# A change to a kernel

A Trainium2 kernel in raw Bass. Each change is traced through the code before it is run; then its result is given, and at the end why.

## The inputs

From the reference program:

~~~python
D_MODEL = 1024
BATCH = 1
SEQ = 256
DEPTH = 2
N_MIXERS = 2
N_META = 16
N_HEADS = 16
QK_NOPE_DIM = 64
QK_ROPE_DIM = 32
QK_HEAD_DIM = QK_NOPE_DIM + QK_ROPE_DIM
V_HEAD_DIM = 64
Q_LORA_RANK = 384
KV_LORA_RANK = 256
ROPE_THETA = 10000.0
Q_BLOCK = 128
POOL_WINDOWS = (2, 4, 8, 16)
N_POOL_GROUPS = len(POOL_WINDOWS)
POOL_GROUP_DIM = D_MODEL // N_POOL_GROUPS
D_FF = 2816
CONV_WIDTH = 3
NORM_EPS = 1e-6
N_MLA_LAYERS = len(range(0, DEPTH, N_MIXERS))
N_POOL_LAYERS = DEPTH - N_MLA_LAYERS
DEPTH_2 = 1
GLA_HEADS = 4
GLA_DK = 64
GLA_DV = 128
GLA_QK_DIM = GLA_HEADS * GLA_DK
GLA_V_DIM = GLA_HEADS * GLA_DV
GATE_RANK = 16
GATE_NORMALIZER = 16.0
CHUNK = 64
CONV_DIM = 512
IN_SPLITS = (GLA_QK_DIM, GLA_QK_DIM, GLA_V_DIM, GLA_V_DIM, GATE_RANK, CONV_DIM, CONV_DIM, CONV_DIM)
IN_DIM = sum(IN_SPLITS)
MIX_DIM = GLA_V_DIM + CONV_DIM
FFN_HIDDEN = int(math.ceil(8 * D_MODEL / 3 / 256) * 256)
PLE_DIM = 256
_drawn_inputs = setup_inputs
def setup_inputs(seed=0):
    out = dict(first_inputs(seed))
    for name, value in second_inputs(seed + 1).items():
        if name != "x":
            out[name + "_2"] = value
    return out
def setup_inputs(seed=0):
    import zlib
    import numpy as np
    out = dict(_drawn_inputs(seed))
    spreads = {}
    factors = {'ffn_conv_b': 4.541, 'b_gate_2': 7.221, 'gn_g_2': 7.096, 'ln2_g_2': 3.187, 'ln3_g_2': 8.0}
    for name, (base, spread) in spreads.items():
        noise = np.random.default_rng([zlib.crc32(name.encode()), seed]).standard_normal(out[name].shape)
        drawn = base * np.exp(spread * noise) if base else spread * noise
        out[name] = __import__('jax').numpy.asarray(drawn.astype(out[name].dtype))
    for name, factor in factors.items():
        out[name] = (out[name] * factor).astype(out[name].dtype)
    return out
~~~

## The kernel

This version passes the check below. Parts that the changes do not touch are left out, as marked.

~~~python
from contextlib import ExitStack
import numpy as np
import concourse.bass as bass
from concourse import mybir
F32 = mybir.dt.float32
F32R = mybir.dt.float32r
I32 = mybir.dt.int32
ALU = mybir.AluOpType
ACT = mybir.ActivationFunctionType
AX = mybir.AxisListType.X
LOOPED = ("e", "fpost0", "fpost1")
P = 128
D = 1024
DC = D // P
META, SEQ = 16, 256
T1 = META + SEQ
# ... lines 17 to 19 left out
NH, NOPE, ROPE, VD = 16, 64, 32, 64
QR, KVR = 384, 256
QC, KC = QR // P, KVR // P
# ... lines 23 to 29 left out
EPS = 1e-6
WINDOWS = (2, 4, 8, 16)
GH, GDK, GDV = 4, 64, 128
FAR, DIAGONAL = 7, 8
LEVEL_ORDER = [DIAGONAL] + list(range(8))
FIRST_LEVEL = LEVEL_ORDER[0]
LEVEL_BEFORE = {b: a for a, b in zip(LEVEL_ORDER, LEVEL_ORDER[1:])}
# ... lines 37 to 43 stand in the diff
    for name, n in names:
        PCOLS[name] = at
        at += n
    return at
NPAR = _place([("mix_pre0", 8), ("mix_pre1", 8), ("mix_post0", 8), ("mix_post1", 8),
# ... lines 49 to 52 left out
               ("b_gate", 2), ("conv2", 12), ("gn", 1)])
# ... lines 54 to 67 left out
FIRST_UNIT, FIRST_BLOCK, UNITS, BLOCKS = {}, {}, [], []
# ... lines 69 to 77 left out
for _i, _x in enumerate(BLOCKS):
# ... lines 79 to 81 left out
class Steps:
    def __init__(self, engine, sem, marks):
        self.engine, self.sem, self.marks = engine, sem, marks
# ... lines 85 to 92 left out
    def step(self, name=None):
        self.n += 1
        if name is not None:
            self.marks[name] = (self.engine, self.n, self.label if self.i is not None else None)
        return self.sem, 1
    def now(self):
        return self.sem, self.n if self.i is None else self.i * self.stride + self.n
def program(nc, dram, marks, final):
    ctx = ExitStack()
    with ctx:
        def sb(name, shape, dt=F32, stack=None):
            return (stack or ctx).enter_context(nc.sbuf_tensor(name, shape, dt))
# ... lines 105 to 107 left out
        def done(name, i=None):
            engine, n, loop = marks.get(name, ("scalar", 1, None))
            stride = marks.get(("stride", engine, loop), 1)
            if final and name not in marks:
                raise KeyError(name)
            if isinstance(i, tuple):
                i, n = i[0], n - i[1] * stride
            return step_sems[engine], n if i is None else i * stride + n
# ... lines 116 to 129 left out
        ident = sb("ident", [P, P])
        ones = sb("ones", [P, P])
        h = sb("h", [P, DC, T1])
        m = sb("m", [P, DC, T1])
        uh = sb("u_high", [P, DC, T1], F32R)
        ul = sb("u_low", [P, DC, T1], F32R)
# ... lines 136 to 149 stand in the diff
        mla = ExitStack()
        Q = sb("q_heads", [96, NH, T1], stack=mla)
        K = sb("k_heads", [96, NH, T1], stack=mla)
        V = sb("v_tokens", [96, 3, D], stack=mla)
# ... lines 154 to 171 left out
        pz = sb("pool_z", [P, 3, D], stack=pl)
# ... lines 173 to 178 left out
        eq = sb("gla_exp_pre", [P, 512])
        ek = sb("gla_exp_suf", [P, 512])
# ... lines 181 to 188 left out
        bank = [ctx.enter_context(nc.psum_tensor(f"bank{b}", [P, 512], F32)) for b in range(8)]
# ... lines 190 to 198 left out
        def _(sp):
            sp.dma_start(par[:, 0:DC], dram["par"][:, 0:DC]).then_inc(gains_in, 16)
            for p, cols in enumerate(first_pieces()):
# ... lines 202 to 208 left out
            for name, units, tiles, _, _ in STREAM:
                n0, cols, src = FIRST_UNIT[name], tiles * P, dram["w_" + name]
                if units < 8:
                    for u in range(units):
# ... lines 213 to 218 left out
                        if n == 1:
                            for dst, src_ in ((ident[:, :], dram["ident"]), (par[:, DC:NPAR], dram["par"][:, DC:NPAR]),
# ... lines 221 to 258 left out
        def _(pe):
# ... lines 260 to 276 left out
            def unit(n, T, xs, chunk_ready=None, middle=None, i=None, order=None):
                U = UNITS[n]
# ... lines 279 to 283 left out
                for at, k in enumerate(order or range(kc)):
# ... lines 285 to 288 left out
                    for b in range(nb):
                        hi, lo = weights(n, k * nb + b)
                        last = three(bank[BLOCKS[U["first"] + b]["bank"]][:, 0:T], hi, lo,
                                     xs[0][:, k, 0:T], xs[1][:, k, 0:T], at == 0, at == kc - 1)
                        if at == kc - 1:
                            last.then_inc(products, 1)
            def blocks_in_turn(n, T, operands, kc):
                U = UNITS[n]
                parts_ready(n)
                for b in range(U["blocks"]):
                    bank_free(U["first"] + b)
                    for k in range(kc):
                        hi, lo = weights(n, k * U["blocks"] + b)
                        rhi, rlo = operands(b, k)
# ... lines 303 to 322 stand in the diff
            def u_ready(name):
                def wait(c):
                    i, k = (c // 2, c % 2) if name == "e" and c < DC - 2 else (None, c)
# ... lines 326 to 328 left out
            def squares(a, n):
                return [acc[:, a, i * P:(i + 1) * P] for i in range(-(-n // P))]
            def ffn_up(l, T, sums_name):
# ... lines 332 to 334 left out
                norm_sums(sums_name, f"{sums_name} acc {DC - 2}", squares(0, T), True)
# ... lines 336 to 352 left out
            def piece_ready(k):
# ... lines 354 to 359 left out
                u_ready("a0")(k)
            unit(n, T1, (uh, ul), piece_ready)
# ... lines 362 to 368 stand in the diff
            for name in ("uqn", "uqr"):
                blocks_in_turn(FIRST_UNIT[name], T1, lambda b, k: (uh[:, k, :], ul[:, k, :]), QC)
# ... lines 371 to 375 left out
            for half in range(2):
                for t, (q0, nq) in enumerate(QT):
# ... lines 378 to 380 left out
                    for k in range(KC):
                        at = slice(k * D + half * 512, k * D + half * 512 + 512)
# ... lines 383 to 385 left out
                        last = nc.tensor.matmul(out, ul[:, QC + k, toks], wh[n % 2][:, at],
                                                start=False, stop=k == KC - 1)
                    last.then_inc(products, 1)
# ... lines 389 to 391 left out
            for s in range(-1, NH + 2):
                if s + 1 < NH:
# ... lines 394 to 397 left out
                    for out, (q0, nq) in ((X[0:96, 0:96], QT[0]), (X[0:96, 96:288], QT[1]), (Y[0:80, 0:T1], QT[2])):
                        last = nc.tensor.matmul(out, Q[:, g, q0:q0 + nq], K[:, g, 0:q0 + nq], start=True, stop=True)
                    last.then_inc(*S.step(f"scores {g}"))
                if s >= 2:
# ... lines 402 to 408 left out
                    for c, (k0, nk) in enumerate(QT):
                        last = nc.tensor.matmul(o[:, k0:T1], V[0:nk, c, g * VD:(g + 1) * VD],
                                                PT[0:nk, g % 2, PTOFF[c]:PTOFF[c] + T1 - k0],
                                                start=c == 0, stop=c == 2)
                    last.then_inc(*S.step(f"values {g}"))
                if 1 <= s <= NH:
# ... lines 415 to 420 left out
                    for out, t, c in ((bank[4][0:96, 0:96], 0, 0), (bank[4][0:96, 96:192], 1, 0),
# ... lines 422 to 425 left out
                        last = nc.tensor.transpose(out, src, ident[0:nq, 0:nq])
                    last.then_inc(*S.step(f"transposes {g}"))
# ... lines 428 to 433 left out
            norm_sums("post0", f"post0 acc {DC - 2}", squares(0, T1), True)
# ... lines 435 to 437 left out
            norm_sums("fpost0", f"fpost0 acc {DC - 2}", squares(0, T1), True)
# ... lines 439 to 442 left out
            for half in range(2):
                for t, (t0, nt_) in enumerate(TT):
                    b = first + half * len(TT) + t
                    bank_free(b)
                    for g in range(2 * half, 2 * half + 2):
                        out = bank[BLOCKS[b]["bank"]][0:nt_, (g % 2) * 256:(g % 2) * 256 + 256]
                        for k in range(2):
                            if t == 0:
                                u_ready("a1")(2 * g + k)
# ... lines 452 to 454 left out
                            last = nc.tensor.matmul(out, ul[:, 2 * g + k, toks], wh[n % 2][:, at],
                                                    start=False, stop=k == 1)
                    last.then_inc(products, 1)
                if half == 0:
                    norm_sums("a1", f"a1 acc {DC - 2}", squares(0, T1), True)
            pe.wait_ge(tables_in, 80)
            for c in range(DC):
# ... lines 462 to 465 left out
                for t, (t0, nt_) in enumerate(TT):
                    last = nc.tensor.matmul(bank[BLOCKS[b]["bank"]][:, t0:T1], pz[0:nt_, t, c * P:(c + 1) * P],
                                            wm[0:nt_, g, WIN_AT[t]:WIN_AT[t] + T1 - t0],
                                            start=t == 0, stop=t == len(TT) - 1)
                last.then_inc(products, 1)
            norm_sums("post1", f"post1 acc {DC - 2}", squares(0, T1), True)
# ... lines 472 to 474 left out
            norm_sums("fpost1", f"fpost1 acc {DC - 2}", squares(0, SEQ), True)
            norm_rows("fpost1", token_rows(R_BANK, SEQ))
            def level(l):
# ... lines 478 to 485 left out
                for half in range(2):
                    part = slice(64 * half, 64 * half + 64)
                    for pair in range(2):
                        for i in range(2):
# ... lines 490 to 493 left out
                            last = nc.tensor.matmul(bank[6 + half][:, o:o + P],
# ... lines 495 to 497 left out
                last.then_inc(*S.step(f"level {l} scores"))
# ... lines 499 to 502 left out
            norm_sums("g", f"g acc {DC - 2}", squares(0, T), True)
# ... lines 504 to 506 left out
            for pair in range(2):
                last = nc.tensor.matmul(bank[6][:, pair * SEQ:(pair + 1) * SEQ], wgu[:, pair * P:(pair + 1) * P],
                                        glr[0:16, :], start=True, stop=True)
            last.then_inc(*S.step("gate logits"))
            for v in range(2):
                n = FIRST_UNIT["gin_v"] + v
                parts_ready(n)
                for t in range(2):
# ... lines 515 to 517 left out
                    for k in range(DC):
# ... lines 519 to 521 left out
                        last = nc.tensor.matmul(out, ul[:, k, toks], wh[n % 2][:, at], start=False, stop=k == DC - 1)
                    last.then_inc(products, 1)
            def gla_out():
                pe.wait_ge(*done(f"level {LEVEL_ORDER[8]} kept 1"))
                pe.wait_ge(freed["a"], BLOCKS[FIRST_BLOCK["gin_v"] + 3]["freed"])
                for head in range(GH):
# ... lines 528 to 533 left out
                                     start=True, stop=False)
                    last = nc.tensor.matmul(o[:, at + P:at + 2 * P], gv[:, 1, ch],
                                            Sd[:, half, (pair * 2 + 1) * P:(pair * 2 + 2) * P], start=False, stop=True)
# ... lines 537 to 543 stand in the diff
            unit(FIRST_UNIT["gin_g"], T, us)
            level(LEVEL_ORDER[1])
            unit(FIRST_UNIT["gin_g"] + 1, T, us, None, lambda: level(LEVEL_ORDER[2]))
# ... lines 547 to 570 left out
            norm_sums("e", f"e acc {DC - 2}", squares(0, T), True)
# ... lines 572 to 574 left out
            norm_sums("out", f"out acc {DC - 2}", squares(0, T), True)
            norm_rows("out", token_rows(R_BANK, T))
        @block.scalar
        def _(act):
# ... lines 579 to 594 left out
            def square(name, c, src, T, sem_and_1, k=None, i=None):
# ... lines 596 to 603 left out
                nc.scalar.activation(sq[:, (c if k is None else k) % 2, 0:T], src, ACT.Square).then_inc(*sem_and_1)
            def u_high(name, c, T, t0, gain, k=None, i=None):
# ... lines 606 to 610 left out
                square(name, c, h[:, c, t0:t0 + T], T, S.step(f"{name} sq {label}"), k, i)
            def post(name, c, n, b, gain, k=None, i=None, stride=0, scale=None):
                T = SEQ if name == "fpost1" else T1
                src = bank[BLOCKS[b]["bank"]][:, 0:T]
                if scale is not None:
# ... lines 616 to 618 left out
                    nc.scalar.activation(sq[:, c % 2, 0:T1], src, ACT.Square, scale=scale)\
                        .then_inc(*S.step(f"{name} sq {c}"))
                else:
                    block_done(b, i, stride)
                    square(name, c, src, T, S.step(f"{name} sq {c if k is None else k}"), k, i)
                nc.scalar.activation(m[:, c, 0:T], src, ACT.Copy,
                                     scale=gain if scale is not None else pcol(gain, c)).then_inc(freed["a"], 1)
            def ffn_up(l, T, conv, skip=0):
# ... lines 627 to 631 left out
                def turn(j, place, before):
                    k, i = place
                    n = n0 + (j if i is None else 2 + int(k[1]))
                    U = UNITS[n]
# ... lines 636 to 658 left out
                nc.scalar.activation(warm[:, :], ident[:, 0:1], ACT.Silu).then_inc(*S.step())
# ... lines 660 to 674 left out
            nc.scalar.activation(warm[:, :], ones[:, 0:1], ACT.Copy).then_inc(*S.step())
            act.wait_ge(gains_in, 16)
            for p, cols in enumerate(first_pieces()):
# ... lines 678 to 685 left out
                for c in range(2 * p, 2 * p + 2):
                    u_high("a0", c, T1, 0, "mix_pre0")
# ... lines 688 to 691 left out
            for j in range(QC + KC):
# ... lines 693 to 696 left out
                nc.scalar.activation(sq[:, j % 2, 0:T1], m[:, j, :], ACT.Square).then_inc(*S.step(f"latent sq {j}"))
# ... lines 698 to 704 left out
            nc.scalar.activation(K[64:96, :, :], kr[64:96, :].unsqueeze(1).to_broadcast([32, NH, T1]), ACT.Copy)\
# ... lines 706 to 751 left out
            for c in range(DC):
                act.wait_ge(*done(f"a1 h {c}"))
                u_high("a1", c, T1, 0, "mix_pre1")
            act.wait_ge(*done("a1 1/rms"))
            for half in range(2):
                for t, (t0, nt_) in enumerate(TT):
                    b = FIRST_BLOCK["pool"] + half * len(TT) + t
                    block_done(b)
                    nc.scalar.activation(pz[0:nt_, t, half * 512:(half + 1) * 512], bank[BLOCKS[b]["bank"]][0:nt_, :],
                                         ACT.Copy, scale=nr[0:nt_, t:t + 1]).then_inc(freed["a"], 1)
# ... lines 762 to 779 left out
            nc.scalar.activation(ek[:, :], eq[:, :], ACT.Exp).then_inc(*S.step())
            act.wait_ge(*S.now())
            nc.scalar.activation(ek[:, :], ek[:, :], ACT.Ln, bias=1.0).then_inc(*S.step("gate log"))
            for v in range(2):
                for t in range(2):
                    b = FIRST_BLOCK["gin_v"] + 2 * v + t
                    block_done(b)
                    act.wait_ge(*done("g 1/rms"))
                    nc.scalar.activation(gv[:, t, v * 256:(v + 1) * 256], bank[BLOCKS[b]["bank"]][:, 0:256],
                                         ACT.Copy, scale=nr[:, t:t + 1]).then_inc(freed["a"], 1)
                high(n + 4 + v)
            def level_exps(l):
                B = 1 << l
                v = lambda t, side: t[:, :].rearrange("p (n s b) -> p n s b", s=2, b=B)[:, :, side, :]
                act.wait_ge(*done(f"level {l} sums"))
                nc.scalar.activation(v(eq, 1), v(pre, 1), ACT.Exp).then_inc(*S.step(f"level {l} exp q"))
                nc.scalar.activation(v(ek, 0), v(suf, 0), ACT.Exp).then_inc(*S.step(f"level {l} exp k"))
# ... lines 797 to 820 left out
            for pair in range(2):
# ... lines 822 to 824 left out
                step = S.step("gla out squares")
                nc.scalar.activation((eq, ek)[pair][:, :], src, ACT.Square).then_inc(*step)
# ... lines 827 to 865 left out
            for u in range(4):
# ... lines 867 to 873 left out
                for c in range(2 * u, 2 * u + 2):
                    act.wait_ge(*done(f"out h {c}"))
                    square("out", c, h[:, c, META:T1], T, S.step(f"out sq {c}"))
        @block.vector
        def _(dve):
# ... lines 879 to 893 left out
            def u_low(name, c, T, t0, gain, k=None, i=None):
                label = c if k is None else k
                dve.wait_ge(*done(f"{name} u high {label}", i))
# ... lines 897 to 945 stand in the diff
                dve.wait_ge(*S.now())
            def scaled(out, b, sem_and_1, T, i=None, stride=0):
                block_done(b, i, stride)
                nc.vector.tensor_tensor(out, bank[BLOCKS[b]["bank"]][:, 0:T], rows[:, 0:T], ALU.mult)\
                    .then_inc(*sem_and_1)
            def freed_wait(b, i=None):
# ... lines 952 to 958 stand in the diff
                    nc.vector.tensor_tensor(m[:, c, 0:Tm], m[:, c, 0:Tm], bank[R_BANK][:, 0:Tm], ALU.mult)\
                        .then_inc(*S.step(f"{name} normed {c}"))
                scale(0)
                for c in range(DC + 1):
                    if c == 1:
                        u_low(nxt, 0, T, t0, gain)
                    if c < DC:
                        dve.wait_ge(*done(f"{name} normed {c}"))
                        nc.vector.tensor_tensor(h[:, c, T1 - Tm:T1], h[:, c, T1 - Tm:T1], m[:, c, 0:Tm], ALU.add)\
                            .then_inc(*S.step(f"{nxt} h {c}"))
                    if c + 1 < DC:
                        scale(c + 1)
                    if c > 1:
# ... lines 972 to 978 stand in the diff
                    k, i = place
                    dve.wait_ge(*done(f"silu {l} {of[0]}", of[1]))
                    dve.wait_ge(*S.now())
                    value = cv[:, 1, 0:T] if conv else ur[:, 1, 2:2 + T]
                    nc.vector.tensor_tensor(xf[:, 0:T], cv[:, 0, 0:T], value, ALU.mult)\
# ... lines 984 to 989 left out
                def turn(j, place, before):
# ... lines 991 to 993 left out
                    dve.wait_ge(*S.now())
                    scaled(ur[:, 0, 2:2 + T_in], b, (freed["v"], 1), T_in, i, 4)
                    scaled(ur[:, 1, 2:2 + T_in], b + 1, (freed["v"], 1), T_in, i, 4)
                    if conv:
# ... lines 998 to 1001 left out
                        for tap in (1, 0):
                            for hf in range(2):
                                if tap == 1:
                                    dve.wait_ge(*done(f"tap 2 {l} {hf} {k}", i))
                                elif hf == 0:
                                    dve.wait_ge(*S.now())
                                nc.vector.scalar_tensor_tensor(
                                    cv[:, hf, 0:T], ur[:, hf, skip + tap:skip + tap + T], pcol(f"cw{l}", (tap * 2 + hf) * FC + j),
                                    cv[:, hf, 0:T], ALU.mult, ALU.add).then_inc(*S.step(f"taps {l} {hf} {k}"))
# ... lines 1011 to 1025 left out
            def ffn_down_lows(l):
                n0 = FIRST_UNIT[f"down{l}"]
                with dve.Fori(0, (DC - 2) // 2) as i:
                    for k in range(2):
# ... lines 1030 to 1035 stand in the diff
            nc.vector.memset(sq[:, :, :], 0.0).then_inc(*S.step())
            nc.vector.memset(acc[:, :, :], 0.0).then_inc(*S.step("constants"))
            for p, cols in enumerate(first_pieces()):
# ... lines 1039 to 1041 left out
                    nc.vector.tensor_tensor(wl[0][:, cols], raw[0][:, cols], wh[0][:, cols].bitcast(F32),
                                            ALU.subtract).then_inc(*signal)
                for c in range(2 * p, 2 * p + 2):
# ... lines 1045 to 1051 stand in the diff
                .then_inc(*S.step("pool gains"))
            for hf in range(2):
# ... lines 1054 to 1060 stand in the diff
                if j < QC + KC:
                    r = bank[R_BANK][:, 0:T1] if j < QC else bank[NORM_BANK][:, P:P + T1]
                    nc.vector.tensor_tensor(m[:, j, :], m[:, j, :], r, ALU.mult).then_inc(*S.step(f"latent {j}"))
                if j >= 1:
# ... lines 1065 to 1067 left out
                    nc.vector.scalar_tensor_tensor(ul[:, c, :], m[:, c, :], g, uh[:, c, :].bitcast(F32),
                                                   ALU.mult, ALU.subtract).then_inc(*S.step(f"c u low {c}"))
            b = FIRST_BLOCK["dkr"]
            dve.wait_ge(*S.now())
            for hf, dst in ((0, kr), (1, rb)):
                block_done(b + hf)
                nc.vector.tensor_tensor(dst[:, :], bank[BLOCKS[b + hf]["bank"]][:, 0:T1], ropeR[:, hf, :], ALU.mult)\
                    .then_inc(freed["v"], 1)
            freed_wait(b + 1)
            nc.vector.tensor_tensor(kr[:, :], kr[:, :], rb[:, :], ALU.add).then_inc(*S.step("k rope full"))
            low(4)
            low(5)
            for q4 in range(4):
                b = FIRST_BLOCK["uqr"] + 2 * q4
                for hf, dst in ((0, ra), (1, rb)):
                    block_done(b + hf)
                    if hf == 0:
                        dve.wait_ge(*S.now())
                    nc.vector.tensor_tensor(dst[:, :], bank[BLOCKS[b + hf]["bank"]][:, 0:T1], rope[:, hf, :], ALU.mult)\
                        .then_inc(freed["v"], 1)
                freed_wait(b + 1)
                for j in range(4):
                    part = slice(32 * j, 32 * j + 32)
                    nc.vector.tensor_tensor(Q[64:96, 4 * q4 + j, :], ra[part, :], rb[part, :], ALU.add)\
                        .then_inc(*S.step())
            low(6)
            for half in range(2):
                for t, (q0, nq) in enumerate(QT):
# ... lines 1096 to 1099 left out
                    nc.vector.tensor_copy(V[0:nq, t, half * 512:(half + 1) * 512], bank[BLOCKS[b]["bank"]][0:nq, :])\
                        .then_inc(freed["v"], 1)
            for s in range(NH + 4):
                if s == 3:
                    low(FIRST_UNIT["wo"] + 1)
                if s < NH:
# ... lines 1106 to 1108 left out
                    nc.vector.tensor_tensor(dv, dv, cmask[:, :].unsqueeze(1).to_broadcast([96, 2, 96]), ALU.add)\
                        .then_inc(*S.step())
                    nc.vector.tensor_tensor(Y[0:80, 192:T1], Y[0:80, 192:T1], cmask[0:80, 0:80], ALU.add)\
                        .then_inc(*S.step())
                    dve.wait_ge(*S.now())
                    for t, src in enumerate((X[0:96, 0:96], X[0:96, 96:288], Y[0:80, 0:T1])):
                        nc.vector.reduce_max(mx[0:QT[t][1], p, t:t + 1], src, AX).then_inc(*S.step())
                    dve.wait_ge(*S.now())
                    nc.vector.tensor_scalar(nb[:, p, :], mx[:, p, :], -SCALE, None, ALU.mult)\
# ... lines 1118 to 1126 left out
                if 1 <= s <= NH:
# ... lines 1128 to 1130 left out
                    dve.wait_ge(*S.now())
                    for t, w in enumerate((96, 192, T1)):
                        nq, at = QT[t][1], (0, 96, 288)[t]
                        step = S.step(f"probs {g}")
                        nc.vector.tensor_scalar(Pp[0:nq, p, at:at + w], Pp[0:nq, p, at:at + w], rc[0:nq, p, t:t + 1],
                                                None, ALU.mult).then_inc(*step)
# ... lines 1137 to 1141 left out
            for u in range(3):
                low(FIRST_UNIT["wo"] + u + 2)
            add_post("post0", "f0", "ffn_pre0", T1, 0, FIRST_UNIT["wo"] + 5)
# ... lines 1145 to 1157 stand in the diff
            for pair in range(2):
                block_done(b + 1 + pair)
                nc.vector.scalar_tensor_tensor(gq[:, pair * T:(pair + 1) * T], bank[BLOCKS[b + 1 + pair]["bank"]][:, 0:T],
                                               float(GDK) ** -0.5, rows[:, 0:T], ALU.mult, ALU.mult)\
# ... lines 1162 to 1167 left out
            for pair in range(2):
                nc.vector.tensor_scalar(pre[:, pair * T:(pair + 1) * T], bank[6][:, pair * T:(pair + 1) * T],
                                        pcol("b_gate", pair), None, ALU.add).then_inc(*S.step())
            dve.wait_ge(*S.now())
            nc.vector.scalar_tensor_tensor(eq[:, :], pre[:, :], -1.0, pre[:, :], ALU.mult, ALU.min)\
# ... lines 1173 to 1177 left out
            nc.vector.scalar_tensor_tensor(pre[:, :], pre[:, :], 0.0, ek[:, :], ALU.min, ALU.subtract)\
                .then_inc(*S.step())
            dve.wait_ge(*S.now())
            nc.vector.tensor_scalar(pre[:, :], pre[:, :], 1.0 / 16.0, None, ALU.mult).then_inc(*S.step("level 0 sums"))
            for v in range(2):
                low(n + 4 + v)
            def level_operands(l):
# ... lines 1185 to 1189 left out
                nc.vector.tensor_tensor(v(ql, 1), v(gq, 1), v(eq, 1), ALU.mult).then_inc(*S.step(f"level {l} q"))
                dve.wait_ge(*done(f"level {l} exp k"))
                nc.vector.tensor_tensor(v(kl, 0), v(gk, 0), v(ek, 0), ALU.mult).then_inc(*S.step(f"level {l} k"))
                if l < FAR:
                    nb_ = 2 * SEQ // (2 * B)
                    total = lambda side: v(pre, side)[:, :, B - 1:B].to_broadcast([P, nb_, B])
                    nc.vector.tensor_tensor(v(suf, 0), v(suf, 0), total(1), ALU.add).then_inc(*S.step())
                    dve.wait_ge(*S.now())
                    nc.vector.tensor_tensor(v(pre, 1), v(pre, 1), total(0), ALU.add)\
                        .then_inc(*S.step(f"level {l + 1} sums"))
            def level_kept(l):
                dve.wait_ge(*done(f"level {l} scores"))
                if l == DIAGONAL:
                    dve.wait_ge(*S.now())
                    dve.wait_ge(tables_in, 16 * 7)
                for half in range(2):
                    if l == FAR:
                        nc.vector.tensor_copy(S01[:, half, :], bank[6 + half][:, 0:2 * P]).then_inc(*S.step(f"level {l} kept {half}"))
                    else:
                        mask = lmask[:, min(l, 7), :].unsqueeze(1).to_broadcast([P, 4, P])
# ... lines 1210 to 1212 left out
                dve.wait_ge(*S.now())
            def conv_in(j):
# ... lines 1215 to 1219 left out
                nc.vector.tensor_tensor(ur[:, 0, 2:2 + T], ur[:, 0, 2:2 + T], ur[:, 1, 2:2 + T], ALU.mult)\
                    .then_inc(*S.step(f"conv in {j}"))
            def conv_y(j):
                dve.wait_ge(*done(f"conv tap 2 {j}"))
                for tap in (1, 0):
                    nc.vector.scalar_tensor_tensor(cv[:, 0, 0:T], ur[:, 0, tap:tap + T], pcol("conv2", 4 * tap + j),
                                                   cv[:, 0, 0:T], ALU.mult, ALU.add).then_inc(*S.step())
                    dve.wait_ge(*S.now())
                freed_wait(FIRST_BLOCK["gin_c"] + 3 * j + 2)
                nc.vector.tensor_tensor(xf[:, 0:T], xf[:, 0:T], cv[:, 0, 0:T], ALU.mult).then_inc(*S.step(f"conv y {j}"))
            def conv_y_low(j):
# ... lines 1231 to 1233 left out
                dve.wait_ge(*S.now())
# ... lines 1235 to 1251 left out
            for j in range(4):
# ... lines 1253 to 1256 left out
                if j == 3:
                    dve.wait_ge(*done("gn rows"))
                    for pair in range(2):
                        o = m[:, 4 + 2 * pair:6 + 2 * pair, 0:T]
                        nc.vector.tensor_tensor(o, o, bank[6 + pair][:, :].rearrange("p (a t) -> p a t", a=2), ALU.mult)\
                            .then_inc(*S.step())
                    dve.wait_ge(*done("gla gate"))
                    dve.wait_ge(*S.now())
                    for head in range(GH):
                        o = m[:, 4 + head, 0:T]
                        nc.vector.scalar_tensor_tensor(o, o, pcol("gn"), m[:, head, 0:T], ALU.mult, ALU.mult)\
# ... lines 1268 to 1275 left out
                conv_y_low(j)
                if j < 2:
                    level_kept(5 + 2 * j)
# ... lines 1279 to 1285 stand in the diff
                block_done(b, i, stride)
                nc.vector.tensor_tensor(h[:, c, META:T1], h[:, c, META:T1], bank[BLOCKS[b]["bank"]][:, 0:T], ALU.add)\
                    .then_inc(freed["v"], 1)
# ... lines 1289 to 1307 left out
                    u_low("e", 2 * i + k, T, META, "ln3", k, i)
                S.leave((DC - 2) // 2)
            for c in range(DC - 2, DC):
# ... lines 1311 to 1317 stand in the diff
                n = FIRST_UNIT["pgate"] + u
                for b in range(2):
                    scaled(cv[:, b, 0:T], FIRST_BLOCK["pgate"] + 2 * u + b, (freed["v"], 1), T)
                if u == 1:
                    low(n + 2)
                for b in range(2):
                    c = 2 * u + b
                    dve.wait_ge(*done(f"ple gate {c}"))
                    nc.vector.tensor_tensor(cv[:, b, 0:T], cv[:, b, 0:T], m[:, c, 0:T], ALU.mult).then_inc(*S.step())
                    dve.wait_ge(*S.now())
# ... lines 1328 to 1334 stand in the diff
                                               ALU.mult, ALU.mult).then_inc(*S.step(f"final {c}"))
        @block.gpsimd
        def _(pool):
# ... lines 1338 to 1343 left out
            def clear(after, T=T1):
                pool.wait_ge(*done(f"{after} sums"))
                nc.gpsimd.memset(acc[:, 0, 0:T], 0.0).then_inc(*S.step())
            def add_square(name, c, T, ready, a=0, k=None):
                label = c if k is None else k
                pool.wait_ge(*ready)
                pool.wait_ge(*S.now())
                step = S.step(f"{name} acc {label}")
                nc.gpsimd.tensor_tensor(acc[:, a, 0:T], acc[:, a, 0:T], sq[:, label % 2, 0:T], ALU.add).then_inc(*step)
# ... lines 1353 to 1359 left out
            def down(l, T):
                n0, b0, name = FIRST_UNIT[f"down{l}"], FIRST_BLOCK[f"down{l}"], f"fpost{l}"
                with pool.Fori(0, (DC - 2) // 2) as i:
                    S.enter(f"down{l}", i)
                    for k in range(2):
                        add_square(name, 2 * i + k, T, done(f"{name} sq {k}", i), k=k)
                        low(n0 + k + 2, i)
                    S.leave((DC - 2) // 2)
                for c in range(DC - 2, DC):
                    if c < DC - 1:
                        add_square(name, c, T, done(f"{name} sq {c}"))
                    low(n0 + c + 2)
            pool.wait_ge(*done("constants"))
            for c in range(DC - 1):
                add_square("a0", c, T1, done(f"a0 sq {c}"))
            low(0)
            low(1)
            clear("a0")
            low(2)
            for j in range(QC + KC):
                pool.wait_ge(*done(f"latent sq {j}"))
                pool.wait_ge(*S.now())
                step = S.step("kv squares" if j == QC + KC - 1 else f"latent acc {j}")
                a = 0 if j < QC else 1
                nc.gpsimd.tensor_tensor(acc[:, a, 0:T1], acc[:, a, 0:T1], sq[:, j % 2, 0:T1], ALU.add).then_inc(*step)
# ... lines 1385 to 1387 left out
            for u in range(4):
                for c in range(2 * u, min(2 * u + 2, DC - 1)):
                    add_square("post0", c, T1, done(f"post0 sq {c}"))
                low(FIRST_UNIT["wo"] + u + 2)
            clear("post0")
            for c in range(DC - 1):
                add_square("f0", c, T1, done(f"f0 sq {c}"))
# ... lines 1395 to 1398 left out
            for c in range(DC - 1):
                add_square("a1", c, T1, done(f"a1 sq {c}"))
            clear("a1")
            for b in range(DC - 1):
                add_square("post1", b, T1, done(f"post1 sq {b}"))
            low(FIRST_UNIT["pool"] + 2)
            clear("post1")
            for c in range(DC - 1):
                add_square("f1", c, SEQ + HISTORY, done(f"f1 sq {c}"))
# ... lines 1408 to 1412 left out
            for c in range(DC - 1):
                add_square("g", c, T, done(f"g sq {c}"))
# ... lines 1415 to 1417 left out
            for u in range(4):
                low(FIRST_UNIT["wout"] + u + 2)
                for c in range(2 * u, min(2 * u + 2, DC - 1)):
                    add_square("f2", c, T, done(f"f2 sq {c}"))
# ... lines 1422 to 1425 left out
            with pool.Fori(0, (DC - 2) // 2) as i:
                S.enter("down2", i)
                for k in range(2):
                    low(n0 + k + 2, i)
                    add_square("e", 2 * i + k, T, done(f"e sq {k}", i), k=k)
                S.leave((DC - 2) // 2)
            for c in range(DC - 2, DC):
                low(n0 + c + 2)
                if c < DC - 1:
                    add_square("e", c, T, done(f"e sq {c}"))
# ... lines 1436 to 1438 left out
            for c in range(DC - 1):
                add_square("out", c, T, done(f"out sq {c}"))
def _tiles(w, nb, order="kb"):
    kc, units = w.shape[0] // P, w.shape[1] // (nb * P)
# ... lines 1443 to 1445 left out
def _layout(x):
# ... lines 1447 to 1453 left out
    a["w_dq"] = _tiles(dqkv[:, 0:QR], 3)
    a["w_dkv"] = _tiles(dqkv[:, QR:QR + KVR], 2)
    krope = np.arange(QR + KVR, QR + KVR + ROPE)
# ... lines 1457 to 1493 left out
    par.update(q_norm=f("mla_q_norm")[0], kv_norm=f("mla_kv_norm")[0], pool_scale=f("pool_scale")[0],
               ln1=f("ln1_g_2")[0], ln2=f("ln2_g_2")[0], ln3=f("ln3_g_2")[0], lnf=f("lnf_g_2"),
               b_gate=f("b_gate_2")[0], conv2=f("conv_w_2")[0], gn=f("gn_g_2")[0])
    a["par"] = np.ascontiguousarray(np.concatenate([_columns(par[name]) for name in PCOLS], axis=1))
    a["ident"] = np.eye(P, dtype=np.float32)
    inv = (1.0 / (np.float32(10000.0) ** (np.arange(0, ROPE, 2, dtype=np.float32) / ROPE))).astype(np.float32)
# ... lines 1500 to 1532 left out
~~~

## The check

Each version is built for the chip and then run in the instruction-level simulator with its race detector on. The run must end, and the outputs must be finite and agree with the reference within bounds. A version can fail by a data race, a semaphore race, a deadlock, NaN or inf, wrong values, a read of memory that it has not written, or a refusal by the build. The simulator fills memory that was never written with NaN and refuses most reads of bytes that still belong to an earlier tile. The race detector takes semaphore waits and drains, with what follows from them, as order. Queue order serves between TensorE's matmuls and transposes, except in the row-tile case below; on another engine it does not order a compute instruction's write after an earlier compute instruction's read, whatever the distance. It also counts as data races, when nothing orders them, two engines on one PSUM bank and 32-partition quadrant, reads included; two matmuls from different row tiles of one tiling mode into one bank and quadrant; and two Pool instructions in which different Q7 cores both read or both write the same 16 partitions, the cores being counted from each operand's start partition. A wait on an engine's compute instruction covers its earlier compute instructions. Most reads of SBUF or PSUM bytes last written under another tensor's name are refused, padding included.

## Change 1, to the kernel above

~~~diff
--- before.py
+++ after.py
@@ -37,7 +37,10 @@
 SLOT = 24 * P
 NORM_BANK, R_BANK = 6, 7
 GUESS, GUESS_A, GUESS_B = 0x5F1FFFF9, 0.703952253, 2.38924456
+FACTOR = -GUESS_A * 3.0 / 8.0
 PIECES = DC // 2
+OVER_D, OVER_Q, OVER_KV, OVER_HEAD = range(4)
+MEAN_OF = (D, QR, KVR, GDV)
 PCOLS = {}
 def _place(names):
     at = 0
@@ -136,14 +139,14 @@
         acc = sb("acc", [P, 2, 3 * P])
         sq = sb("sq", [P, 2, 3 * P])
         rows = sb("r_rows", [P, T1])
-        nx = sb("norm_x", [P, 8])
-        nh = sb("norm_half", [P, 8])
         nt = sb("norm_t", [P, 8])
+        eps_w = sb("eps_weights", [P, P])
+        over = sb("mean_weights", [P, len(MEAN_OF)])
+        row_ident = sb("row_ident", [P, P])
         ny = sb("norm_y", [P, 8])
         nr = sb("norm_1_by_rms", [P, 8])
         warm = sb("warm", [P, 1])
         psg = sb("pool_gains", [P, 8])
-        diag = sb("norm_diag", [P, 8 * P])
         ur = sb("conv_in", [P, 2, 2 + T1])
         cv = sb("conv_out", [P, 2, T1])
         xf = sb("x_full", [P, T1])
@@ -303,20 +306,27 @@
                         last = three(bank[BLOCKS[U["first"] + b]["bank"]][:, 0:T], hi, lo, rhi, rlo,
                                      k == 0, k == kc - 1)
                     last.then_inc(products, 1)
-            def norm_sums(name, after, squares, last_chunk=False):
+            def norm_sums(name, after, squares, last_chunk=False, over_what=None):
+                n, sums = len(squares), bank[NORM_BANK]
+                what = over_what or [OVER_D] * n
                 pe.wait_ge(*done(after))
+                nc.tensor.matmul(sums[:, 0:n], eps_w[:, :], ones[:, 0:n], start=True, stop=False,
+                                 skip_group_check=True)
                 for c, x in enumerate(squares):
-                    last = nc.tensor.matmul(bank[NORM_BANK][:, c:c + 1], x, ones[:, 0:1], start=True, stop=True)
+                    last = nc.tensor.matmul(sums[:, c:c + 1], x, over[:, what[c]:what[c] + 1], start=False,
+                                            stop=not last_chunk and c == n - 1, skip_group_check=True)
                 if last_chunk:
                     pe.wait_ge(*done(f"{name} sq {DC - 1}"))
-                    for c in range(len(squares)):
-                        last = nc.tensor.matmul(bank[NORM_BANK][:, 8 + c:9 + c], sq[:, (DC - 1) % 2, c * P:(c + 1) * P],
-                                                ones[:, 0:1], start=True, stop=True)
+                    for c in range(n):
+                        last = nc.tensor.matmul(sums[:, c:c + 1], sq[:, (DC - 1) % 2, c * P:(c + 1) * P],
+                                                over[:, OVER_D:OVER_D + 1], start=False, stop=c == n - 1,
+                                                skip_group_check=True)
                 last.then_inc(*S.step(f"{name} sums"))
             def norm_rows(name, outs):
-                pe.wait_ge(*done(f"{name} diagonal"))
+                pe.wait_ge(*done(f"{name} inverse"))
                 for c, out in enumerate(outs):
-                    last = nc.tensor.matmul(out, ones[:, :], diag[:, c * P:c * P + out.shape[1]], start=True, stop=True)
+                    last = nc.tensor.matmul(out, ny[:, c:c + 1].to_broadcast([P, P]), row_ident[:, 0:out.shape[1]],
+                                            start=True, stop=True)
                 last.then_inc(*S.step(f"{name} rows"))
             def token_rows(b, n, at=0):
                 return [bank[b][:, at + i * P:at + min((i + 1) * P, n)] for i in range(-(-n // P))]
@@ -362,7 +372,8 @@
             norm_sums("a0", f"a0 acc {DC - 2}", squares(0, T1), True)
             unit(n + 1, T1, (uh, ul), None, lambda: norm_rows("a0", token_rows(R_BANK, T1)))
             unit(n + 2, T1, (uh, ul), None,
-                 lambda: norm_sums("c", "kv squares", squares(0, T1) + squares(1, T1)))
+                 lambda: norm_sums("c", "kv squares", squares(0, T1) + squares(1, T1),
+                                   over_what=[OVER_Q] * 3 + [OVER_KV] * 3))
             norm_rows("c", token_rows(R_BANK, T1) + token_rows(NORM_BANK, T1, P))
             for k in range(QC):
                 u_ready("c")(k)
@@ -537,7 +548,8 @@
                 last.then_inc(*S.step("gla out"))
             def gla_norm_sums():
                 norm_sums("gn", "gla out squares",
-                          [(eq, ek)[c // 4][:, (c % 4) * P:(c % 4 + 1) * P] for c in range(8)])
+                          [(eq, ek)[c // 4][:, (c % 4) * P:(c % 4 + 1) * P] for c in range(8)],
+                          over_what=[OVER_HEAD] * 8)
             def gla_norm_rows():
                 norm_rows("gn", [bank[6 + c // 4][:, (c % 4) * P:(c % 4 + 1) * P] for c in range(8)])
             level(LEVEL_ORDER[0])
@@ -897,49 +909,33 @@
                 nc.vector.scalar_tensor_tensor(ul[:, c, 0:T], h[:, c, t0:t0 + T], pcol(gain, c),
                                                uh[:, c, 0:T].bitcast(F32), ALU.mult, ALU.subtract)\
                     .then_inc(*S.step(f"{name} u low {label}"))
-            def norm(name, slices):
-                n = slices[-1][1]
-                parts = name not in ("c", "gn")
+            def norm(name, n):
                 dve.wait_ge(*done(f"{name} sums"))
-                for c0, c1, inv in slices:
-                    nc.vector.tensor_scalar(nx[:, c0:c1], bank[NORM_BANK][:, c0:c1], inv, EPS, ALU.mult, ALU.add)\
-                        .then_inc(*S.step())
-                dve.wait_ge(*S.now())
-                if parts:
-                    nc.vector.scalar_tensor_tensor(nx[:, 0:n], bank[NORM_BANK][:, 8:8 + n], slices[0][2], nx[:, 0:n],
-                                                   ALU.mult, ALU.add).then_inc(*S.step())
-                    dve.wait_ge(*S.now())
-                x, ax, t, y = nx[:, 0:n], nh[:, 0:n], nt[:, 0:n], ny[:, 0:n]
+                x, t, y = bank[NORM_BANK][:, 0:n], nt[:, 0:n], ny[:, 0:n]
                 nc.vector.tensor_scalar(t.bitcast(I32), x.bitcast(I32), 1, None, ALU.arith_shift_right)\
                     .then_inc(*S.step())
-                nc.vector.tensor_scalar(ax, x, GUESS_A * GUESS_A, None, ALU.mult).then_inc(*S.step())
                 dve.wait_ge(*S.now())
                 nc.vector.tensor_scalar(y.bitcast(I32), t.bitcast(I32), -1.0, float(GUESS), ALU.mult, ALU.add)\
                     .then_inc(*S.step())
-                def times_y(by):
-                    dve.wait_ge(*S.now())
-                    nc.vector.tensor_tensor(t, y, y, ALU.mult).then_inc(*S.step())
-                    dve.wait_ge(*S.now())
-                    nc.vector.tensor_tensor(t, t, by, ALU.mult).then_inc(*S.step())
-                    dve.wait_ge(*S.now())
-                times_y(x)
+                dve.wait_ge(*S.now())
+                nc.vector.tensor_tensor(t, y, y, ALU.mult).then_inc(*S.step())
+                dve.wait_ge(*S.now())
+                nc.vector.tensor_tensor(t, x, t, ALU.mult).then_inc(*S.step())
+                dve.wait_ge(*S.now())
                 nc.vector.scalar_tensor_tensor(y, t, -GUESS_B, y, ALU.add, ALU.mult).then_inc(*S.step())
-                times_y(ax)
+                dve.wait_ge(*S.now())
+                nc.vector.tensor_tensor(t, y, y, ALU.mult).then_inc(*S.step())
+                dve.wait_ge(*S.now())
+                nc.vector.scalar_tensor_tensor(t, x, GUESS_A * GUESS_A, t, ALU.mult, ALU.mult).then_inc(*S.step())
+                dve.wait_ge(*S.now())
                 nc.vector.scalar_tensor_tensor(t, t, -10.0 / 3.0, t, ALU.add, ALU.mult).then_inc(*S.step())
                 dve.wait_ge(*S.now())
-                nc.vector.scalar_tensor_tensor(y, t, 5.0, y, ALU.add, ALU.mult).then_inc(*S.step())
-                dve.wait_ge(*S.now())
+                nc.vector.scalar_tensor_tensor(y, t, 5.0, y, ALU.add, ALU.mult).then_inc(*S.step(f"{name} inverse"))
                 if name in ("a1", "g"):
-                    nc.vector.tensor_scalar(nr[:, 0:n], y, -GUESS_A * 3.0 / 8.0, None, ALU.mult)\
-                        .then_inc(*S.step(f"{name} 1/rms"))
-                if name == "a1":
-                    return
-                for c in range(n):
-                    step = S.step(f"{name} diagonal")
-                    nc.vector.tensor_scalar(diag[:, c * P:(c + 1) * P], ident[:, :], ny[:, c:c + 1],
-                                            -GUESS_A * 3.0 / 8.0, ALU.mult, ALU.mult).then_inc(*step)
-            def one(T, a=0):
-                return [(a, a + -(-T // P), 1.0 / D)]
+                    dve.wait_ge(*S.now())
+                    nc.vector.tensor_scalar(nr[:, 0:n], y, FACTOR, None, ALU.mult).then_inc(*S.step(f"{name} 1/rms"))
+            def tiles_of(T):
+                return -(-T // P)
             def keep_rows(name, T):
                 dve.wait_ge(*done(f"{name} rows"))
                 nc.vector.tensor_copy(rows[:, 0:T], bank[R_BANK][:, 0:T]).then_inc(*S.step())
@@ -952,7 +948,7 @@
                 dve.wait_ge(freed["v"], BLOCKS[b]["freed"] if i is None else 4 * i + BLOCKS[b]["freed"])
             def add_post(name, nxt, gain, T, t0, unit):
                 Tm = SEQ if name == "fpost1" else T1
-                norm(name, one(Tm))
+                norm(name, tiles_of(Tm))
                 low(unit)
                 dve.wait_ge(*done(f"{name} rows"))
                 def scale(c):
@@ -972,7 +968,7 @@
                         u_low(nxt, c - 1, T, t0, gain)
             def ffn_up(l, T, conv, name, skip=0):
                 n0, T_in = FIRST_UNIT[f"up{l}"], T + skip
-                norm(name, one(T_in))
+                norm(name, tiles_of(T_in))
                 low(n0 + 2, None, f"first high {l} 0")
                 keep_rows(name, T_in)
                 def x_full(place, of):
@@ -1030,6 +1026,9 @@
                         low(n0 + k + 2, i)
                 low(n0 + DC)
             nc.vector.memset(ones[:, :], 1.0).then_inc(*S.step())
+            nc.vector.memset(eps_w[:, :], EPS / P).then_inc(*S.step())
+            for i, n in enumerate(MEAN_OF):
+                nc.vector.memset(over[:, i:i + 1], 1.0 / n).then_inc(*S.step())
             nc.vector.memset(ur[:, :, :], 0.0).then_inc(*S.step())
             nc.vector.memset(mx[:, :, :], 0.0).then_inc(*S.step())
             nc.vector.memset(sm[:, :, :], 1.0).then_inc(*S.step())
@@ -1045,7 +1044,8 @@
                     u_low("a0", c, T1, 0, "mix_pre0")
             low(1)
             dve.wait_ge(tables_in, 64)
-            norm("a0", one(T1))
+            nc.vector.tensor_scalar(row_ident[:, :], ident[:, :], FACTOR, None, ALU.mult).then_inc(*S.step())
+            norm("a0", tiles_of(T1))
             low(2)
             keep_rows("a0", T1)
             nc.vector.tensor_tensor(psg[:, :], pcol("pool_scale", 0, 8), pcol("mix_post1", 0, 8), ALU.mult)\
@@ -1054,7 +1054,7 @@
                 nc.vector.tensor_tensor(ropeR[:, hf, :], rope[:, hf, :], rows[:, :], ALU.mult).then_inc(*S.step())
             for j in range(QC + KC):
                 scaled(m[:, j, :], FIRST_BLOCK["dq"] + j, (freed["v"], 1), T1)
-            norm("c", [(0, 3, 1.0 / QR), (3, 6, 1.0 / KVR)])
+            norm("c", 6)
             low(3)
             dve.wait_ge(*done("c rows"))
             for j in range(QC + KC + 1):
@@ -1145,13 +1145,13 @@
             ffn_up(0, T1, True, "f0")
             ffn_down_lows(0)
             add_post("fpost0", "a1", "mix_pre1", T1, 0, FIRST_UNIT["down0"] + DC + 1)
-            norm("a1", one(T1))
+            norm("a1", tiles_of(T1))
             add_post("post1", "f1", "ffn_pre1", SEQ + HISTORY, META - HISTORY, FIRST_UNIT["pool"] + 2)
             ffn_up(1, SEQ, True, "f1", HISTORY)
             ffn_down_lows(1)
             T = SEQ
             add_post("fpost1", "g", "ln1", T, META, FIRST_UNIT["down1"] + DC + 1)
-            norm("g", one(T))
+            norm("g", tiles_of(T))
             keep_rows("g", T)
             n, b = FIRST_UNIT["gin_a"], FIRST_BLOCK["gin_a"]
             scaled(glr[:, :], b, (freed["v"], 1), T)
@@ -1279,7 +1279,7 @@
                 if j == 0:
                     level_operands(6)
                 if j == 2:
-                    norm("gn", [(0, 8, 1.0 / GDV)])
+                    norm("gn", 8)
                 if j == 3:
                     low(n + 8 + j)
             def add_block(c, b, i=None, stride=0):
@@ -1311,7 +1311,7 @@
                 add_block(c, b0 + c)
                 low(n0 + c + 2)
                 u_low("e", c, T, META, "ln3")
-            norm("e", one(T))
+            norm("e", tiles_of(T))
             low(FIRST_UNIT["pgate"] + 2)
             keep_rows("e", T)
             for u in range(4):
@@ -1328,7 +1328,7 @@
                     nc.vector.tensor_tensor(h[:, c, META:T1], h[:, c, META:T1], cv[:, b, 0:T], ALU.add)\
                         .then_inc(*S.step(f"out h {c}"))
                 dve.wait_ge(*S.now())
-            norm("out", one(T))
+            norm("out", tiles_of(T))
             dve.wait_ge(*done("out rows"))
             for c in range(DC):
                 nc.vector.scalar_tensor_tensor(m[:, c, 0:T], h[:, c, META:T1], pcol("lnf", c), bank[R_BANK][:, 0:T],
~~~

### Trace

1. Hunks in order.
- Constants: adds `FACTOR`, `OVER_*`, `MEAN_OF`; all source names (`D, QR, KVR, GDV, GUESS_A`) are defined above them.
- SBUF: drops `nx`, `nh`, `diag`; adds `eps_w` [128,128], `over` [128,4], `row_ident` [128,128].
- `norm_sums`: a start=True matmul puts EPS in bank 6 columns 0:n; weighted sums then accumulate into those columns.
- `norm_rows`: waits `inverse`; stationary is a broadcast `ny` column, moving is `row_ident`.
- Calls for "c" and "gn" pass `over_what`.
- `norm`: works straight on PSUM bank 6 as `x`; no `nx`, `nh` or diagonal.
- `add_post`, `ffn_up` and direct calls pass a count.
- Set-up memsets of `eps_w` and `over`; `row_ident` is made after `tables_in` 64.

2. Who writes `eps_w` and `over` before the first PE read? The memsets sit after `memset(ones...)` and before `memset(acc...).then_inc(*S.step("constants"))`. Pool does `pool.wait_ge(*done("constants"))`, then produces "a0 acc 6", and the first `norm_sums` does `pe.wait_ge(*done(after))` with that name. A wait on a DVE step covers earlier DVE steps, so the chain DVE, Pool, PE orders all five memsets. `over` is filled for i = 0..3 at columns 0..3, so no column is unwritten.

3. `row_ident`: it reads `ident` after `dve.wait_ge(tables_in, 64)`, the wait the earlier reads of `ident` in the diagonal stood behind. Its PE reader waits "a0 inverse", a later DVE step. Covered.

4. Sums by hand, "a0": n = 3. The eps matmul gives 128 × EPS/128 = EPS in columns 0:3 of every partition. It is `first_mm` for bank 6, so bits of the whole bank clear and those of columns 0, 1, 2 set. Then column c adds acc tile c times 1/1024 (start=False, bit set, so it adds). After "a0 sq 7" the last chunk adds to the same columns. The result is mean + EPS, what `nx` held. Does any start=True inside one call clear the bits midway? No: only the first matmul has start, and no other PE instruction is printed inside the function. The Trainium skill's PSUM page says that a flagless matmul adds where the bit is set, so this pattern accumulates. That page also warns that a later `first_mm` in the bank would break an open group; none lies between.

5. "c": squares are acc 0 tiles 0..2 then acc 1 tiles 0..2; weights are OVER_Q ×3 then OVER_KV ×3. Pool puts j < QC in acc 0, so the pairing is right. "gn": 8 tiles, OVER_HEAD = 1/128. Neither uses last_chunk, so stop falls on c = n-1 of the first loop. The other columns end without their own stop; every matmul of the group carries `skip_group_check=True`, and PSUM's `last_mm` has no hardware effect.

6. Does the longer DVE life of bank 6 meet a PE writer? The last read of `x` is the `GUESS_A * GUESS_A` line, before "inverse". "c" rows write bank 6 from column 128, and "gn" rows write all of it; both wait `inverse`. Gate logits write bank 6 after needing `glr`, which comes after `norm("g")` and `keep_rows`. "a1" has no rows, so its next bank 6 writer is "post1 sums"; that waits on Pool, fed by ACT, which first did `act.wait_ge(*done("a1 1/rms"))`. Level scores use bank 6, but `gla_out` waits `level 7 kept 1`, the last level, before the gn sums. The block-to-bank table is left out; banks 6 and 7 carry the sums and rows, and nothing printed places a unit block there in these windows.

7. Operand legality. `tensor_tensor(t, x, t)` and `scalar_tensor_tensor(t, x, ..., t)` have one PSUM input each, the second being SBUF; two would read zeros by the Trainium skill's PSUM page. Reading PSUM as int32 is 4-byte aligned; every output is in SBUF. The integer shift has the same immediate form on new memory.

8. Newton chain: t = bits >> 1; wait; y = GUESS - t; wait; t = y²; wait; t = x·t; wait; y = (t - B)·y; wait; t = y²; wait; t = x·A²·t; wait; t = (t - 10/3)·t; wait; y = (t + 5)·y. Each link has `dve.wait_ge(*S.now())`, so both reads after writes and writes after reads are ordered. The factor is moved into `row_ident` and `nr`, used once each: values are unchanged. `nr` has its own wait before reading y.

9. Rows: out[i, j] = Σk ny[k, c]·FACTOR·δ(k, j) = FACTOR·ny[j, c], the same on every partition i. For c = 2 of T1 the width is 16, and `row_ident[:, 0:16]` picks tokens 0..15. The unused tokens 16..127 of that tile have zero squares, so x = EPS and y is finite; 0 × finite adds nothing. Shapes are [128,128] stationary by up to [128,128] moving. Is a zero-step stationary legal? The TensorE operand carries start, steps and counts; the Trainium skill states no ban on step 0 there, and its fast-load column-step range includes 0. This is unproved for the builder, though the description admits it.

10. New hazard: PE now reads `ny` in `norm_rows`, and the next norm rewrites it. Is each read closed? a0, f0, f1, g, e: `keep_rows` waits `rows`. c: `dve.wait_ge(*done("c rows"))`. post0, fpost0, post1, fpost1: `add_post` waits rows. gn: `dve.wait_ge(*done("gn rows"))` at j = 3. out is last. The third FFN's call lies in left-out lines, but its shared `ffn_up` calls `keep_rows`. For a1 the reader is the DVE `nr` line; "post1 sums" depends on "a1 1/rms". Closed.

11. Counts: `tiles_of(272)` = 3, `tiles_of(256)` = 2, matching `squares(0, T1)` and `squares(0, SEQ)` for fpost1, and T for g, e and out. `norm` covers 6 and 8 for c and gn, within the [P, 8] tiles. SBUF shrinks by the 4 KiB `diag` and the two small tiles against 1 KiB and 16 bytes added.

12. Removed waits: those around `nx` and `parts` went with their instructions; "diagonal" has no printed user left, and `inverse` now signals once per norm. No new wait runs backwards, so no cycle appears.

13. Weighing: no certain fault. The riskiest new access is PE's direct read of `ny`, closed by `dve.wait_ge(*done(f"{name} rows"))` before each next norm; next is the zero-step stationary operand, a small build risk. The forecast is a pass.

Verdict before the run: it passes the check (chance of passing: 83 in 100).

### Result

The version passed the check. It also gave the right result on a Trainium2 chip.

## Why change 1 passed

A near version failed with a data race:

~~~text
PsumBankConflict: PSUM bank conflict (core 0): PE WRITE(bank6) and the earlier Activation READ(bank6) both use PSUM bank 6, partitions 0-31, and nothing orders them: the earlier instruction is Activation instruction #601 and engine PE is only synchronized with Activation instructions through #599.
Prior Instruction I-5845 : ACT Activation out=[dt.float32@gla_exp_pre_set:[[512, 128], [1, 512]]] in=[dt.float32@bank6_set:[[512, 128], [1, 512]], 0, 1, 0] func=ActivationFunctionType.Square  update:S[scalar_steps]++1
[cut]
~~~

From that version to this one:

~~~diff
--- before.py
+++ after.py
@@ -310,7 +310,7 @@
                 n, sums = len(squares), bank[NORM_BANK]
                 what = over_what or [OVER_D] * n
+                pe.wait_ge(*done(after))
                 nc.tensor.matmul(sums[:, 0:n], eps_w[:, :], ones[:, 0:n], start=True, stop=False,
                                  skip_group_check=True)
-                pe.wait_ge(*done(after))
                 for c, x in enumerate(squares):
                     last = nc.tensor.matmul(sums[:, c:c + 1], x, over[:, what[c]:what[c] + 1], start=False,
~~~

The easiest place to break is the new first matmul of `norm_sums`. It writes `EPS` into bank 6 with `start=True` and reads only the constants `eps_w` and `ones`, so no operand ties it to whatever last used the bank.

In the "gn" call the earlier user is ScalarE: `nc.scalar.activation((eq, ek)[pair][:, :], src, ACT.Square).then_inc(*step)`. The message shows that for `gla_exp_pre`, which is `eq`, the source is bank 6.

Here `pe.wait_ge(*done(after))` with `after` = "gla out squares" comes before the eps matmul. Both `pair` trips take that step name, so the mark holds the last one, and a wait on it covers the first as well.

The near version puts the eps matmul ahead of that wait. Its run reports a PE write to bank 6 against Activation #601, I-5845, with PE synchronized only through #599. The printed part does not name the PE instruction; it is likely the eps matmul, the only one that the diff moves across the wait.

The deciding rule is in the message and in the Trainium skill's PSUM page: two engines on one bank and quadrant must be ordered, reads included. The page records a hardware error for such collisions; no chip run of the near version is shown.

The trace in hindsight. The forecast was right. Steps 2 and 6 decided it only in part. Step 2 quotes `pe.wait_ge(*done(after))`, but to order the memsets of `eps_w` and `over`. Step 6 follows bank 6 against DVE reads and other PE writers and leaves out the ScalarE square that reads it before the "gn" sums, so the access that broke in the near version was never closed; step 13 names `ny` as riskiest instead.

Step 6 rested on the left-out block-to-bank table, and step 10 on the left-out third `ffn_up` call. The result settles step 9's doubt: the build took the zero-step stationary operand, and the chip run gave the right result.

To carry over. When an accumulation group gains a leading matmul that reads only constants, check that the PE wait before it also covers the last reader of its PSUM bank on every engine and in every call, since the operands no longer force that order.
